# A change to a kernel

A Trainium2 kernel in raw Bass. Each change is traced through the code before it is run; then its result is given, and at the end why.

## The inputs

From the reference program:

~~~python
D_MODEL = 1024
BATCH = 1
SEQ = 512
DEPTH = 1
NSA_HEADS = 16
NSA_KV_GROUPS = 2
NSA_HEADS_PER_GROUP = NSA_HEADS // NSA_KV_GROUPS
NSA_HEAD_DIM = 64
CMP_BLOCK = 32
CMP_STRIDE = 16
CMP_HIDDEN = 256
SLC_BLOCK = 64
SLC_TOPN = 16
WINDOW = 512
Q_BLOCK = 128
ROPE_THETA = 500000.0
ROPE_DIM = NSA_HEAD_DIM // 4
FORCED_SCORE = 1.0e4
RET_HEADS = 8
RET_KEY_DIM = 64
RET_VAL_DIM = 128
RET_CHUNK = 128
RET_ROPE_THETA = 10000.0
D_FF = 2816
EPS = 1e-6
GN_EPS = 1e-5
NEG_INF = -1e30
NSA_Q_W = NSA_HEADS * NSA_HEAD_DIM
NSA_KV_W = NSA_KV_GROUPS * NSA_HEAD_DIM
NSA_GATE_W = 3 * NSA_HEADS
RET_QK_W = RET_HEADS * RET_KEY_DIM
RET_V_W = RET_HEADS * RET_VAL_DIM
IN_WIDTHS = (NSA_Q_W, NSA_KV_W, NSA_KV_W, NSA_KV_W, NSA_KV_W, NSA_KV_W, NSA_KV_W,
             NSA_GATE_W, RET_QK_W, RET_QK_W, RET_V_W, RET_V_W, 2 * D_MODEL)
D_IN = sum(IN_WIDTHS)
CHUNK = 64
D_MIX = D_MODEL
DIFF_HEADS = 4
DIFF_QK_DIM = 64
DIFF_V_DIM = 2 * DIFF_QK_DIM
DIFF_WIDTH = DIFF_HEADS * DIFF_V_DIM
def setup_inputs(seed=0):
    out = dict(first_inputs(seed))
    for name, value in second_inputs(seed + 1).items():
        if name != "x":
            out[name + "_2"] = value
    return out
def setup_inputs(seed=0):
    import zlib
    import numpy as np
    out = dict(_drawn_inputs(seed))
    spreads = {}
    factors = {'ffn1_norm': 5.458,
     'mix_norm': 4.074,
     'cmp_pos_emb': 3.727,
     'ret_gn_gain': 8.0,
     'ffn2_norm': 7.522,
     'final_norm': 2.933,
     'rel_bias_2': 3.162,
     'ada_b_2': 4.879,
     'norm_g_2': 3.673,
     'diff_q_norm_2': 8.0,
     'diff_k_norm_2': 8.0,
     'diff_lambda_2': 5.944,
     'diff_sub_norm_2': 4.576,
     'mla_q_a_norm_2': 8.0,
     'mla_kv_a_norm_2': 8.0,
     'w_uq_2': 3.551,
     'w_uk_2': 3.914,
     'mla_q_norm_2': 8.0,
     'mla_k_norm_2': 8.0}
    for name, (base, spread) in spreads.items():
        noise = np.random.default_rng([zlib.crc32(name.encode()), seed]).standard_normal(out[name].shape)
        drawn = base * np.exp(spread * noise) if base else spread * noise
        out[name] = __import__('jax').numpy.asarray(drawn.astype(out[name].dtype))
    for name, factor in factors.items():
        out[name] = (out[name] * factor).astype(out[name].dtype)
    return out
~~~

## The kernel

This version passes the check below. Parts that the changes do not touch are left out, as marked.

~~~python
from contextlib import ExitStack
import math
import numpy as np
import concourse.bass as bass
from concourse import mybir
F32 = mybir.dt.float32
F32R = mybir.dt.float32r
BF16 = mybir.dt.bfloat16
I32 = mybir.dt.int32
ALU = mybir.AluOpType
ACT = mybir.ActivationFunctionType
AX = mybir.AxisListType.X
P = 128
S = 512
D = 1024
KD = D // P
NT = S // P
# ... lines 18 to 23 left out
HEADS = 16
GROUPS = 2
DH = 64
NCMP = (S - 32) // 16 + 1
NCP = 32
NROW = 2 * NCP
RH = 8
SCALE = DH ** -0.5
# ... lines 32 to 52 left out
G_C, G_ADAB, G_MOD, G_EPS, G_GNEPS, G_MISC, G_RST = 64, 72, 96, 124, 125, 126, 132
# ... lines 54 to 56 left out
def constants():
# ... lines 58 to 85 left out
    for rep in range(4):
        for i, b in enumerate(STEP_BUCKET):
# ... lines 88 to 95 left out
    decay = np.where(d[None] >= 0, np.exp(np.maximum(d, 0)[None] * lg[:, None, None]), 0.0) * SCALE
    return c, decay.astype(np.float32)
def build(nc, A, out):
    ctx = ExitStack()
    with ctx:
        ctx.enter_context(nc.allow_non_contiguous_dma(reason="short vectors of one number a feature"))
        names = {}
        def sem(name):
            if name not in names:
                names[name] = ctx.enter_context(nc.semaphore(name))
            return names[name]
        base = [16512]
        def at(name, shape, dt, offset=None):
            size = int(np.prod(shape[1:])) * 4
            if offset is None:
                offset = base[0]
                base[0] += (size + 31) // 32 * 32
            assert offset + size <= 229344, (name, offset + size)
# ... lines 114 to 120 stand in the diff
        xg = at("xg", [P, KD, S], F32, base[0] - KD * S * 4)
        w_raw = [at(f"w_raw{i}", [P, 2048], F32) for i in range(2)]
        w_hi = [at(f"w_hi{i}", [P, 2048], F32R) for i in range(2)]
        w_lo = [at(f"w_lo{i}", [P, 2048], F32R) for i in range(2)]
# ... lines 125 to 142 left out
        swapped = [at(f"swapped{i}", [P, S], F32, ARENA + kb * KB) for i, kb in enumerate((94, 27, 90, 32))]
# ... lines 144 to 153 left out
        qT = at("qT", [P, KD, S], F32, N0)
        kv_c = at("kv_c", [P, 2, S], F32, N0 + 16 * KB)
        kv_s = at("kv_s", [P, 2, S], F32, N0 + 20 * KB)
        kz = at("kz", [P, 2, GROUPS, S], F32, N0 + 24 * KB)
        mask = at("mask", [P, S], F32, N0 + 32 * KB)
        vtok = at("vtok", [P, NT, 256], F32, N0 + 40 * KB)
        gates = at("gates", [P, NT, 48], F32, N0 + 44 * KB)
        T3 = at("T3", [P, 2, 16, NROW], F32, ARENA)
        w1 = at("w1", [P, 16, 256], F32, ARENA + 8 * KB + 256)
        w1v = [at(f"w1v{i}", [P, n, 256], F32, o) for i, (n, o) in enumerate(((8, ARENA + 84 * KB), (4, ARENA + 80 * KB), (4, N0 + 34 * KB)))]
# ... lines 164 to 177 left out
        Pm = [at(f"Pm{i}", [P, 2, S], F32, ARENA + (80 + 4 * i) * KB) for i in range(2)]
        PTm = [at(f"PTm{i}", [P, 2, S], F32, ARENA + (88 + 4 * i) * KB) for i in range(2)]
# ... lines 180 to 234 left out
        bias = at("bias", [P, NT, S], F32, ARENA + 40 * KB)
# ... lines 236 to 249 left out
        bank = [ctx.enter_context(nc.psum_tensor(f"bank{i}", [P, S], F32)) for i in range(8)]
# ... lines 251 to 317 left out
        q_hi = [part(f"q_hi{h}", kb) for h, kb in enumerate((24, 40, WH, WL))]
        k_hi = [part(f"k_hi{h}", kb) for h, kb in enumerate((26, 42, WH + 2, WL + 2))]
        q_rope = [part(f"q_rope{h}", kb) for h, kb in enumerate((28, 44, WH + 4, WL + 4))]
        kp_hi = [part(f"kp_hi{h}", kb) for h, kb in enumerate((30, 56, WH + 6, WL + 6))]
        KP_AT = (48, 50, 58, 94)
        kp = [part(f"kp{h}", kb, F32) for h, kb in enumerate(KP_AT)]
        kp_lo = [part(f"kp_lo{h}", kb) for h, kb in enumerate(KP_AT)]
# ... lines 325 to 327 left out
        for i, name in enumerate(names_in_order):
# ... lines 329 to 333 left out
        for s, (parts, kt, w) in enumerate(slabs):
# ... lines 335 to 358 left out
        pair_units = lambda hp, ts: [(hp, t, br) for t in ts for br in range(2)]
        second = pair_units(1, (3, 2, 1, 0))
        UNITS = pair_units(0, range(NT))
        UNITS += second[:2]
        for t in range(NT):
# ... lines 364 to 371 stand in the diff
        FULL_AT = {COMPRESSED: 0}
        for hp in range(1, 8):
            FULL_AT[max(u for u in range(U0) if UNITS[u][0] == hp)] = hp
        swap_buf = lambda r: swapped[r % 2 if r < 10 else r % 2 * 2 if r < 18 else 0 if r < 20 else 3]
        swap_of = lambda j: j if j < 10 else j - 1
        swap_used = {**{r: r - 1 for r in range(2, 10)}, **{r: r for r in range(12, 19)}, 19: 20}
        attended = lambda u: u + 1 - sum(1 for w in UNITS[:u + 1] if w[0] is None)
        @block.sync
        def _(sp):
            def load(dst, src, name):
                sp.dma_start(dst, src).then_inc(sem(name), 16)
# ... lines 383 to 388 left out
            for i in range(10):
                src = qT[:, i, :] if i < 8 else kv_s[:, i - 8, :]
# ... lines 391 to 396 left out
            def swap_halves(src, half, evacuated):
                r = count.get("swaps", 0)
                count["swaps"] = r + 1
                sp.wait_ge(acc_free, evacuated)
                if r in swap_used:
                    sp.wait_ge(sem("rope_done"), swap_used[r])
                for b in (0, 64):
                    for o in (0, half):
                        sp.dma_start(swap_buf(r)[b + o:b + o + half, :], src[b + half - o:b + 2 * half - o, :]).then_inc(sem(f"swap_landed{r % 2}"), 16)
            load(cst[:, 0:2 * P], A["consts"][:, 0:2 * P], "ident_landed")
            load_x(0)
            for s, (parts, kt, w) in enumerate(slabs):
# ... lines 409 to 419 left out
                if s >= 2:
                    sp.wait_ge(s_hi, s - 1)
                    sp.wait_ge(s_lo, s - 1)
                v = slab_view(w_raw[s % 2], s)
                for k0, k1, c0, c1, src in parts:
# ... lines 425 to 427 left out
                    sp.dma_start(dst, src).then_inc(s_raw[s % 2], 16)
                for tile in early.get(s - 3, []):
                    swap_halves(*tile)
                if 3 <= s < 19:
                    i = s - 3
                    if i >= 3:
                        sp.wait_ge(sem("ada_used"), i - 2)
                    load(ada_w[i % 3][:, :], wa[:, i // 2, 1536 * (i % 2):1536 * (i % 2) + 1536], f"ada_landed{i % 3}")
                if s == first_slab["qk"] + 1:
                    sp.wait_ge(acc_full, first_acc["qk"])
                    load(pos_tok[:, :], A["cmp_pos_emb"][0].rearrange("(c j) d -> c (j d)", j=2), "pos_tok_landed")
                    load(w1[:, :, :], A["cmp_k_w1"][0].rearrange("(c p) n -> p c n", p=P), "cmp_landed")
                    for i, n2 in enumerate(("cmp_k_w2", "cmp_v_w2")):
                        for dup in range(2):
                            load(w2[:, i, :, 64 * dup:64 * dup + 64], A[n2][0].rearrange("(c p) n -> p c n", p=P), "cmp_landed")
                if s == first_slab["qk"] + 3:
                    sp.wait_ge(sem("rs_ready"), 2)
# ... lines 445 to 448 left out
                        c0 += n
                if s == first_slab["zg"] + 1:
                    for i in range(2):
                        sp.wait_ge(sem(f"bias_stored{i}"), 128)
                    for h in range(4):
                        for t in range(NT):
                            if h:
                                sp.wait_ge(sem("nm_ready"), 80 + 4 * h - 3 + t)
                            else:
                                sp.wait_ge(sem("s_full"), U0 + 8)
                            load(bias[:, t, :], bias_dram[h, t * P:(t + 1) * P, :], f"bias_landed{t}")
                if s == first_slab["ffn1_up1"] + 3:
                    sp.wait_ge(sem("ada_used"), 16)
                    for i in range(2):
                        load(gate_b[32 * i:32 * i + 1, :], A["ada_b_2"][0:1, 2 * D + S * i:2 * D + S * i + S], "gate_b_landed")
                if s == first_slab["ffn1_down1"] + 4:
                    sp.wait_ge(sem("mod_rows_ready"), 3)
                    for j in range(6):
                        q = 32 * (j % 4)
                        load(mod_dram[j * S:(j + 1) * S].rearrange("(o n) -> o n", o=1), mod_rows[j // 4][q:q + 1, :], "mod_stored")
                if s == first_slab["ffn1_down1"] + 6:
                    sp.wait_ge(sem("mod_stored"), 16 * 6)
                    load(mod_turn[:, :], mod_dram[0:2 * D].rearrange("(k p) -> k p", p=P), "mod_landed")
                if s == first_slab["zg"] + 2:
                    sp.wait_ge(sem("nm_ready"), 84)
                    load(gate_row[:, :], mod_dram[2 * D:3 * D].rearrange("(o n) -> o n", o=1).broadcast_to([P, D]), "gate_landed")
                for pair, at_slab in enumerate((first_slab["rv"], first_slab["rv"], first_slab["rg"], first_slab["rg"] + 1)):
                    if s == at_slab:
                        if pair < 2:
                            sp.wait_ge(sem("o_free"), 8)
                        else:
                            sp.wait_ge(sem("r_m"), 8 * (pair - 1))
                        for h in (2 * pair, 2 * pair + 1):
                            load(dec[h % 4], A["decay"][h], f"dec_landed{h % 4}")
                if s == first_slab["ffn2_up0"] + 2:
                    sp.wait_ge(acc_full, first_acc["ffn2_up0"])
# ... lines 485 to 487 left out
            for i in range(2 * NT):
                cols, t = slice(i // NT * 512, i // NT * 512 + 512), i % NT
                sp.wait_ge(sem("osb_ready"), i + 1)
                sp.dma_start(out[0, t * P:(t + 1) * P, cols], osb[:, t, cols]).then_inc(sem("out_stored"), 16)
            sp.wait_ge(sem("out_stored"), 32 * NT)
        @block.gpsimd
# ... lines 494 to 503 stand in the diff
            pool.wait_ge(sem("hidden_ready"), 1)
            for i in range(16):
                t = i % 4
                pool.wait_ge(sem(f"bias_landed{t}"), 16 * (i // 4 + 1))
                pool.tensor_add(bias[:, t, :], bias[:, t, :], hidden[t]).then_inc(sem("bias_ready"), 1)
        count = {}
        def tick(ins, name):
            ins.then_inc(sem(name), 1)
            count[name] = count.get(name, 0) + 1
            return count[name]
        UNITS2 = [(kind, h, t) for kind in (1, 0) for h in range(4) for t in range(NT)]
# ... lines 515 to 523 left out
        def _(act):
# ... lines 525 to 545 left out
            def square(n, k):
# ... lines 547 to 549 left out
                if n == 3:
                    if k > 1:
                        act.wait_ge(sem("sqg_added"), max(1, k - 2))
                    act.activation(sqg[k % 2][:, :], x[:, k, :], ACT.Square, scale=col[:, G_ROOT + k:G_ROOT + k + 1]).then_inc(sem("nsqg"), 1)
                act.activation((sq_w if n == 2 else sq)[k % 2][:, :], x[:, k, :], ACT.Square).then_inc(sem("nsq"), 1)
                if n == 3:
                    act.activation(xg[:, k, :], x[:, k, :], ACT.Copy, scale=col[:, G_OUT + k:G_OUT + k + 1]).then_inc(sem("xg_ready"), 1)
            def high(n, k):
                act.wait_ge(acc_free, first_acc[("xT", "ffn1_down1", "wout")[n]] + k + 1)
                g = (G_F1, G_MIX, G_F2)[n] + k
                act.activation(h_hi[:, k, :], x[:, k, :], ACT.Copy, scale=col[:, g:g + 1]).then_inc(sem("h_hi_ready"), 1)
# ... lines 561 to 570 left out
            def deviation(n):
# ... lines 572 to 574 left out
                act.activation((std, std, std_w, rsf)[n][:, :], bank[5][:, :], ACT.Sqrt, bias=col[:, G_EPS:G_EPS + 1], scale=1.0 / D).then_inc(sem("nstd"), 1)
            def big_norm(n):
# ... lines 577 to 581 left out
                else:
                    act.wait_ge(sem("gmm"), 1)
                    act.activation(std[:, :], bank[4][:, :], ACT.Sqrt, bias=col[:, G_EPS2:G_EPS2 + 1], scale=1.0 / D).then_inc(sem("token_std"), 1)
# ... lines 585 to 591 left out
            def norm_square(src):
# ... lines 593 to 595 left out
                tick(act.activation(nsq[q % 4][:, :], src, ACT.Square), "ssq")
            def norm_sqrt(sums, batch, parts, scale):
# ... lines 598 to 600 left out
                ins = act.activation(std[parts, :], bank[5][parts, :], ACT.Sqrt, bias=col[parts, G_EPS:G_EPS + 1], scale=scale)
                tick(ins, "sstd")
# ... lines 603 to 610 left out
            for k in range(4, KD):
                act.wait_ge(sem("x_full"), k - 3)
                act.activation(h_hi[:, k, :], bank[k][:, :], ACT.Copy, scale=col[:, G_F1 + k:G_F1 + k + 1]).then_inc(sem("h_hi_ready"), 1)
# ... lines 614 to 616 left out
            for t in range(NT):
                act.activation(xsq[:, :], xin[:, t, :], ACT.Square, accum_out=xstat[:, 0, t:t + 1]).then_inc(sem("x_sums"), 1)
                act.wait_ge(sem("x_sums"), t + 1)
            act.activation(xstat[:, 1, :], xstat[:, 0, :], ACT.Sqrt, bias=col[:, G_EPS:G_EPS + 1], scale=1.0 / D).then_inc(sem("nstd"), 1)
            act.wait_ge(sem("cols_ready"), 2)
            act.activation(sc_f[:, :], col[:, G_C:G_C + KD], ACT.Silu).then_inc(sem("c_silu"), 1)
            def ffn(f, n):
                def gate(i, a):
                    if f == "ffn2" and a < first_acc["ffn2_down0"]:
                        prepare(i)
                    if i % 2 == 0:
                        m = count.get("act_gate", 0)
                        act.wait_ge(acc_free, a + 1)
                        tick(act.activation(silu[m % 2][:, :], silu[m % 2][:, :], ACT.Silu), "act_gate")
# ... lines 631 to 644 left out
            def signs(i):
# ... lines 646 to 648 left out
                act.activation(step_of(i)[:, :], posb, ACT.Sign, bias=tsig[:, b:b + 1]).then_inc(sem("sign_ready"), 1)
            def prepare(i):
                if i == 7:
                    act.wait_ge(sem("lam_sum"), 1)
                    act.activation(lamt[:, 2:4], bank[7][:, 0:2], ACT.Exp).then_inc(sem("lam_exp"), 1)
# ... lines 654 to 663 left out
            def vg(i, a):
                act.wait_ge(sem("rst_ready"), 1)
                act.wait_ge(acc_full, a + 1)
                act.activation(gates[:, i, :], bank[a % 4][:, 256:304], ACT.Sigmoid, scale=col[:, G_RST + i:G_RST + i + 1]).then_inc(sem("gates_ready"), 1)
            each_slab("vg", vg, 2)
            def exps(u, b, n, maps, scale):
                act.wait_ge(sem("nm_ready"), attended(u))
                if u >= 2:
                    act.wait_ge(sem("pt_full"), u - 1)
# ... lines 673 to 681 stand in the diff
                if u >= 2:
                    act.wait_ge(sem("pv_done"), attended(u - 2))
                for i in range(maps):
                    last = act.activation(PTm[u % 2][:, i, 0:n], bank[4 + i][:, 0:n], ACT.Copy)
                last.then_inc(sem("pt_evac"), 1)
# ... lines 687 to 693 stand in the diff
                act.activation(seen, seen, ACT.Exp, scale=SCALE).then_inc(sem("p_exp"), 1)
# ... lines 695 to 701 stand in the diff
            exps1(0)
            for u in range(U0):
                if u + 1 < U0:
                    exps1(u + 1)
                evac1(u)
                if u == 2:
                    act.wait_ge(sem("gelu_in"), 1)
                    act.activation(gl[1][:, :], gl[0][:, :], ACT.Tanh, scale=0.7978845608028654).then_inc(sem("gelu_tanh"), 1)
# ... lines 710 to 716 left out
            def value_rows(i, a):
# ... lines 718 to 722 left out
                for e in range(2):
                    ins = act.activation(rv[:, t, s * 256 + e * P:s * 256 + e * P + P], bank[a % 4][:, e * P:e * P + P], ACT.Copy,
                                         scale=col[:, G_RST + t:G_RST + t + 1], accum_out=rsum[:, t, e:e + 1])
# ... lines 726 to 729 left out
            def rg(i, a):
# ... lines 731 to 735 left out
                if i == 1:
                    act.wait_ge(sem("r_sums"), 1)
                    act.activation(rstd[:, :], bank[4][:, :], ACT.Sqrt, bias=col[:, G_GNEPS:G_GNEPS + 1], scale=1.0 / P).then_inc(sem("r_std"), 1)
# ... lines 739 to 751 left out
            def bias_out(t):
# ... lines 753 to 755 left out
                act.activation(bout[t % 2][:, :], bank[6 + t % 2][:, :], ACT.Copy, scale=1.0 / SCALE).then_inc(sem("bias_out"), 1)
# ... lines 757 to 820 left out
                act.activation(q_rope[h][own, :], qm[own, 4 + h // 2, :], ACT.Copy).then_inc(sem("head_hi"), 1)
                act.activation(kp_hi[h], kp[h], ACT.Copy).then_inc(sem("head_hi"), 1)
            def diff_values(i, a):
                if i == 0:
# ... lines 825 to 831 stand in the diff
                act.activation(dv[:, t, s * 256:(s + 1) * 256], bank[a % 4][:, 0:256], ACT.Copy, scale=col[:, G_RST + t:G_RST + t + 1]).then_inc(acc_free, 1)
                if i == 4:
                    for b in range(2):
                        act.wait_ge(sem(f"bias_stored{b}"), 128)
# ... lines 836 to 838 left out
            each_slab("cq", latent, 2, 1)
            each_slab("dqa", latent_squares, 2)
            each_slab("uq", key_squares, 6)
            each_slab("dkb", query_squares, 2)
            each_slab("ukv", rest_squares, 8)
            each_slab("dv", diff_values, 4)
            def head_out(i):
                act.wait_ge(sem("pv_done"), 64 + 4 * i + 4)
                act.activation((latent_out + diff_out)[i], bank[6 + i % 2][:, :], ACT.Copy).then_inc(sem("o_free"), 1)
            def weigh_second_map(v):
                u = U0 + v
                p1 = Pm[u % 2][:, 1, :]
                act.wait_ge(sem("sum_ready"), attended(u))
                act.activation(p1, p1, ACT.Copy, scale=mstat[:, u % 2, 7:8]).then_inc(sem("map1_ready"), 1)
            for v in range(len(UNITS2)):
# ... lines 854 to 860 stand in the diff
                    high_parts(2 + v // 2)
                if v >= 5 and v % 4 == 1:
                    head_out(v // 4 - 1)
            head_out(7)
# ... lines 865 to 879 left out
        def _(pe):
# ... lines 881 to 894 left out
            def mm3(o, l, r, first, last):
                pe.matmul(o, l[0], r[0], start=first, stop=False)
                pe.matmul(o, l[0], r[1], start=False, stop=False)
                return pe.matmul(o, l[1], r[0], start=False, stop=last)
# ... lines 899 to 910 left out
            def first_tiles(wh, wl, places, src, ready, between=None):
# ... lines 912 to 915 left out
                for k in range(KD):
# ... lines 917 to 919 left out
                    for i, (k0, cols) in enumerate(places):
# ... lines 921 to 940 left out
            def norm_sum(weights, quarter, start, stop, again=False):
# ... lines 942 to 945 left out
                if not again:
                    tick(ins, "smm")
            def widen(batch, quarter, row, n=1):
# ... lines 949 to 955 left out
                if n == 1:
                    c = 32 * (quarter % 2) + row
                    tick(pe.matmul(wide_bank(j)[:, :], pick[:, c:c + 1].to_broadcast([P, P]), rs_rows[quarter // 2][:, :], start=True, stop=True), "wide_full")
# ... lines 959 to 962 left out
                tick(ins, "wide_full")
# ... lines 964 to 1074 left out
            def compress(c, first=False, last=False):
                for i in range(2):
                    w = w1[:, c, :] if i == 0 else w1v[0][:, c, :] if c < 8 else w1v[c // 4 - 1][:, c % 4, :]
                    ins = pe.matmul(bank[7][64 * i:64 * i + NROW, 0:256], T3[:, i, c, :], w, start=first, stop=last)
# ... lines 1079 to 1093 left out
            def scores(u):
                hp, t, br = UNITS[u]
                if u >= 2:
                    pe.wait_ge(sem("p_exp"), u - 1)
                if hp is None:
                    pe.wait_ge(sem("rope_done"), 11)
                    for m in range(8):
                        ins = pe.matmul(bank[2 * (u % 2)][:, 2 * m * NCP:2 * (m + 1) * NCP], qT[:, m, t * P:(t + 1) * P],
                                        kcz[:, :, m // 4, :], start=True, stop=True)
# ... lines 1103 to 1112 stand in the diff
                if u:
                    pe.wait_ge(sem("pt_evac"), u)
                for i in range(maps):
                    if i:
                        pe.wait_ge(sem("p1_ready"), attended(u))
                    for b in range(blocks):
                        ins = pe.transpose(bank[4 + i][:, b * P:(b + 1) * P], Pm[u % 2][:, i, b * P:(b + 1) * P], ident)
                ins.then_inc(sem("pt_full"), 1)
# ... lines 1121 to 1127 stand in the diff
                for j in range(4):
                    ins = pe.transpose(bank[4][:, j * P:(j + 1) * P], sc[t % 2][:, 4 * j:4 * j + 4, :], ident)
                ins.then_inc(sem("pt_full"), 1)
            def values(u):
                hp, t, br = UNITS[u]
# ... lines 1133 to 1145 stand in the diff
                    if hp == 0:
                        pe.wait_ge(sem("pt_evac"), u + 1)
                    for t in range(NT):
                        for e in range(2):
                            h = 2 * hp + e
                            ins = pe.matmul(place(e, t), vcz[:, h % 4, hp // 4, :], pTc[:, t, h // 4, :], start=False, stop=t == NT - 1)
# ... lines 1152 to 1161 left out
            for u in range(U0):
                if u + 2 < U0:
# ... lines 1164 to 1167 left out
                if u < 2:
                    for c in (12 + 2 * u, 13 + 2 * u):
                        ins = compress(c, last=c == 15)
# ... lines 1171 to 1179 left out
            values(U0 - 1)
# ... lines 1181 to 1244 left out
            for m in range(KD):
                for i, src in enumerate(((a_hi, a_lo), (r_hi, r_lo))):
# ... lines 1247 to 1382 left out
            def values2(v):
# ... lines 1384 to 1391 left out
                ins.then_inc(sem("pv_done"), 1)
# ... lines 1393 to 1410 left out
            pe.wait_ge(sem("pt_evac"), U0 + len(UNITS2))
# ... lines 1412 to 1453 left out
        def _(dve):
            def done(ins, name="dve_seq"):
                dve.wait_ge(sem(name), tick(ins, name))
# ... lines 1457 to 1492 left out
            def add_square(n, k):
                s_, t_ = (sq_w, sqsum_w) if n == 2 else (sq, sqsum)
# ... lines 1495 to 1601 left out
            def prepare(m):
# ... lines 1603 to 1610 left out
                if m == 1:
# ... lines 1612 to 1615 left out
                    done(dve.tensor_scalar(lim, lim, 64.0, None, ALU.add))
                if m == 2:
                    a0, a1, a2, a3 = (z[:, :] for z in ang)
                    done(dve.tensor_scalar(a0, posb, cst[:, C_MISC + 1:C_MISC + 2], None, ALU.mult))
                    done(dve.tensor_scalar(a1, a0, 1.0 / (2 * math.pi), None, ALU.mult))
                    done(dve.tensor_scalar(a1, a1, 12582912.0, None, ALU.add))
                    done(dve.tensor_scalar(a1, a1, 12582912.0, None, ALU.subtract))
                    for part in TURN:
                        done(dve.scalar_tensor_tensor(a0, a1, -part, a0, ALU.mult, ALU.add))
                    done(dve.tensor_scalar(a1, a0, math.pi / 2, None, ALU.add))
                    done(dve.tensor_scalar(a2, a1, math.pi, -2 * math.pi, ALU.is_gt, ALU.mult))
# ... lines 1627 to 1630 left out
                if m == 3:
                    for q in range(4):
                        r = slice(32 * q, 32 * q + 32)
                        done(dve.tensor_scalar(thr[r, :], posb[r, q:S:4], cst[r, C_MISC:C_MISC + 1], None, ALU.add))
                if m == 4:
                    dve.wait_ge(sem("dcol_full"), 1)
                    done(dve.tensor_copy(dcol[:, :], bank[4][:, 0:4]))
                    done(dve.tensor_scalar(dsig[:, :], bank[4][:, 0:4], 0.5, None, ALU.mult))
                    for q in range(4):
                        r = slice(32 * q, 32 * q + 1)
                        done(dve.scalar_tensor_tensor(dsig[r, :], bank[4][r, 4:8], 0.5, dsig[r, :], ALU.mult, ALU.add))
                    done(dve.memset(wf[:, :], 0.0))
                    done(dve.memset(wsig[:, :], 0.0))
                    done(dve.tensor_scalar(tsig[:, :], thr[:, :], -1.0, 0.5, ALU.mult, ALU.add))
# ... lines 1645 to 1648 left out
                    for i, w in enumerate((wf, wsig)):
# ... lines 1650 to 1654 left out
                if m == 6:
                    done(dve.tensor_mul(col[:, G_ROOT:G_ROOT + KD], col[:, G_FIN:G_FIN + KD], col[:, G_FIN:G_FIN + KD]))
                    done(dve.tensor_scalar(col[:, G_ROOT:G_ROOT + KD], col[:, G_ROOT:G_ROOT + KD], EPS, None, ALU.add), "root_in")
                    done(dve.tensor_mul(col[:, G_OUT:G_OUT + KD], col[:, G_FIN:G_FIN + KD], col[:, G_MOD + 8:G_MOD + 16]), "gain_out")
                    done(dve.memset(col[:, G_EPS2:G_EPS2 + 1], EPS * EPS), "gain_out")
                if m == 5:
# ... lines 1661 to 1663 left out
                    done(dve.tensor_scalar(col[:, G_SUB:G_SUB + 1], col[:, G_SUB:G_SUB + 1], 1.0 - LAM_INIT, None, ALU.mult))
            step_at = [8]
            def steps(i):
# ... lines 1667 to 1669 left out
                tick(dve.tensor_scalar(step_of(i)[:, :], posb, thr[:, b:b + 1], None, ALU.is_ge), "step_ready")
# ... lines 1671 to 1675 left out
            def ffn(f, n):
                for half in range(2):
# ... lines 1678 to 1692 left out
                    if f == "ffn1" and half:
                        dve.wait_ge(sem("ada_full"), 1)
                        dve.wait_ge(sem("gate_b_landed"), 32)
                        tick(dve.tensor_copy(mod_rows[0][:, :], bank[7][:, :]), "mod_rows_ready")
                        for q in (0, 32):
                            tick(dve.tensor_add(mod_rows[1][q:q + 1, :], bank[6][q:q + 1, :], gate_b[q:q + 1, :]), "mod_rows_ready")
                    for m in range(KD):
                        free(dve.scalar_tensor_tensor(x[:, m, :], take()[:, :], 0.5, x[:, m, :], ALU.mult, ALU.add))
# ... lines 1701 to 1717 left out
            def rope_key(i):
                rope(kv_s[:, i, :], cosN, sinN,
                     [(kz[64 * e:64 * e + 64, i, g, :], (64 * g, 64 * g + 64)) for g in range(GROUPS) for e in range(2)])
            for j in range(12):
                scale_tile((qT[:, j, :] if j < 8 else (kv_c, kv_s)[(j - 8) // 2][:, j % 2, :]))
# ... lines 1723 to 1728 left out
                if j == 5:
                    dve.wait_ge(sem("mod_full"), 1)
                    done(dve.tensor_add(col[:, G_MOD:G_MOD + 16], bank[7][:, 32:48], col[:, G_ADAB:G_ADAB + 16]))
                    done(dve.scalar_tensor_tensor(col[:, G_MOD + 8:G_MOD + 16], col[:, G_MOD + 8:G_MOD + 16], 1.0, col[:, G_N2:G_N2 + 8], ALU.add, ALU.mult), "mod_ready")
                if 1 <= j <= 8:
                    rope(qT[:, j - 1, :], cosN, sinN, [(qT[:, j - 1, :], (0, P))])
# ... lines 1735 to 1739 left out
                if j >= 8 and j < 10:
                    i = j - 8
                    for g in range(GROUPS):
                        for odd in range(2):
                            q = slice(64 * g, 64 * g + 64)
                            tokens = kv_c[q, i, :].rearrange("p (n c two) -> p two c n", c=8, two=2)[:, odd, :, :]
                            for late in range(2):
                                blocks = T3[64 * odd:64 * odd + 64, i, 8 * late:8 * late + 8, NCP * g:NCP * g + NCMP]
                                place = posT[q, odd, 8 * late:8 * late + 8].unsqueeze(2).to_broadcast([64, 8, NCMP])
                                tick(dve.tensor_add(blocks, tokens[:, :, late:late + NCMP], place), "T3_ready")
                    if i:
                        tick(dve.memset(T3[:, :, :, NCMP:NROW:NCP], 0.0), "T3_ready")
# ... lines 1752 to 1754 left out
            for t in range(NT):
                dve.wait_ge(sem("gates_ready"), t + 1)
                scale_rows(vtok[:, t, :], t, 256)
# ... lines 1758 to 1761 left out
            done(dve.memset(mask[:, 0:S - P], 0.0))
            done(dve.tensor_copy(mask[:, S - P:S], cst[:, C_CAUS:C_CAUS + P]))
            def gelu_in():
# ... lines 1765 to 1767 left out
                done(dve.tensor_scalar(gl[0][:, :], gl[0][:, :], 0.044715, 1.0, ALU.mult, ALU.add))
                done(dve.tensor_mul(gl[0][:, :], gl[0][:, :], hid[:, :]), "gelu_in")
            def gelu_out():
                dve.wait_ge(sem("gelu_tanh"), 1)
                done(dve.scalar_tensor_tensor(hid[:, :], gl[1][:, :], 1.0, hid[:, :], ALU.add, ALU.mult), "hid_cmp_ready")
            def hidden_rows():
                dve.wait_ge(sem("hidT_full"), 1)
                for i in range(2):
                    turned = bank[7][:, 256:512].rearrange("p (c i g n) -> p c i g n", c=2, i=2, g=2)[:, :, i, :, 0:NCMP]
                    done(dve.tensor_scalar(hidT[:, :, i, :, 0:NCMP], turned, 0.5, None, ALU.mult), "dve_seq" if i else "hidT_ready")
# ... lines 1778 to 1796 left out
            def cmp_peaks(u, t):
                n = 8 * t + 8
                s_ = sc[t % 2][:, :, 0:n]
                add = cst[:, C_CADD + t * NCP:C_CADD + t * NCP + n].unsqueeze(1).to_broadcast([P, HEADS, n])
                dve.wait_ge(sem("s_full"), u + 1)
                if t >= 2:
                    dve.wait_ge(sem("pt_full"), UNITS.index((None, t - 2, None)) + 1)
                done(dve.tensor_add(s_, bank[2 * (u % 2)][:, :].rearrange("p (h n) -> p h n", h=HEADS)[:, :, 0:n], add))
                done(dve.reduce_max(sstat[:, 0, :], s_, AX))
                done(dve.tensor_sub(s_, s_, sstat[:, 0, :].unsqueeze(2).to_broadcast([P, HEADS, n])), "cmp_in")
            def cmp_weigh(u, t):
                n = 8 * t + 8
                s_ = sc[t % 2][:, :, 0:n]
                dve.wait_ge(sem("p_exp"), u + 1)
                if t == 0:
                    done(dve.tensor_mul(s_, s_, cst[:, C_CM01:C_CM01 + n].unsqueeze(1).to_broadcast([P, HEADS, n])))
                done(dve.reduce_sum(sstat[:, 1, :], s_, AX))
                if t == 0:
                    done(dve.tensor_scalar(sstat[:, 1, :], sstat[:, 1, :], 1e-20, None, ALU.max))
# ... lines 1816 to 1824 stand in the diff
                if hp is None:
                    if front is not None:
                        sums(front, 2)
                    cmp_peaks(u, t)
# ... lines 1829 to 1841 stand in the diff
            def pair_low(hp):
# ... lines 1843 to 1852 stand in the diff
            for u in range(U0):
                if UNITS[u][0] is None:
                    cmp_weigh(u, UNITS[u][1])
                else:
                    if u == U0 - 1:
# ... lines 1858 to 1876 left out
                if u + 2 < U0:
# ... lines 1878 to 1901 left out
            def centre(i):
# ... lines 1903 to 1906 left out
                tick(dve.scalar_tensor_tensor(v, rsum[:, t, :].unsqueeze(2).to_broadcast([P, 2, P]), -1.0 / P, v, ALU.mult, ALU.add), "rv_ready")
            def decays(i):
# ... lines 1909 to 1913 left out
                for e in range(2):
# ... lines 1915 to 1917 left out
                    tick(dve.tensor_mul(rS[2 * (i % 2) + e][:, 0:n], bank[4 + e][:, 0:n], dec[d][:, 0:n]), "r_m")
# ... lines 1919 to 1926 left out
            def spread_scale(half):
                dve.wait_ge(sem("r_wide"), half + 1)
                for q in range(4):
                    h = 4 * half + q
                    dve.wait_ge(sem("r_o"), h + 1)
                    done(dve.scalar_tensor_tensor(ro[:, h, :], ro[:, h, :], col[:, G_GN + h:G_GN + h + 1], bank[4 + q][:, :], ALU.mult, ALU.mult), "r_scaled")
# ... lines 1933 to 1937 left out
            for m in range(KD):
# ... lines 1939 to 1941 left out
                if m == 1:
                    dve.wait_ge(sem("r_std"), 1)
                    done(dve.reciprocal(rinv[:, :], rstd[:, :]), "r_inv")
# ... lines 1945 to 1982 left out
            def spread(what, i):
                if what == "k":
                    j = count.get("wide_used", 0)
                    dve.wait_ge(sem("wide_full"), j + 1)
                    done(dve.scalar_tensor_tensor(kp[i], ckr[:, 1, :], col[:, G_KP:G_KP + 1], wide_bank(j)[:, :], ALU.mult, ALU.mult))
# ... lines 1988 to 1992 left out
            def low_part(h, i):
# ... lines 1994 to 2003 left out
                tick(ins, "head_split")
            def evacuate(dst, t=None):
# ... lines 2006 to 2017 left out
                if slot == 3:
                    dve.wait_ge(sem("nstd"), 4)
                    done(dve.reciprocal(rsf[:, :], rsf[:, :]))
# ... lines 2021 to 2038 left out
                if slot == 27:
                    dve.wait_ge(sem("sign_ready"), 64)
                    for t in range(NT):
                        done(dve.tensor_scalar(hidden[t], posb, lim[:, t:t + 1], NEG, ALU.is_ge, ALU.mult), "hidden_ready" if t == 3 else "dve_seq")
# ... lines 2043 to 2072 left out
            def peaks2(v):
# ... lines 2074 to 2077 left out
                add = hidden[t] if kind else bias[:, t, :]
# ... lines 2079 to 2089 left out
                tick(dve.tensor_scalar(mstat[:, u % 2, 7:8], mstat[:, u % 2, 7:8], neglam, None, ALU.mult), "sum_ready")
            def weigh2(v):
# ... lines 2092 to 2096 left out
                    tick(dve.scalar_tensor_tensor(p0, p0, mstat[:, u % 2, 6:7], Pm[u % 2][:, 1, :], ALU.mult, ALU.add), "p_ready")
                    return
                sums(u, 1)
                dve.wait_ge(sem("sum_ready"), attended(u))
                tick(dve.tensor_scalar(p0, p0, mstat[:, u % 2, 6:7], None, ALU.mult), "p_ready")
# ... lines 2102 to 2163 left out
~~~

## The check

Each version is built for the chip and then run in the instruction-level simulator with its race detector on. The run must end, and the outputs must be finite and agree with the reference within bounds. A version can fail by a data race, a semaphore race, a deadlock, NaN or inf, wrong values, a read of memory that it has not written, or a refusal by the build. The simulator fills memory that was never written with NaN and refuses most reads of bytes that still belong to an earlier tile.

## Change 1, to the kernel above

~~~diff
--- before.py
+++ after.py
@@ -114,7 +114,7 @@
             return nc.alloc_sbuf_tensor_at(name, shape, dt, offset=offset)
         cst = at("cst", [P, C_END], F32)
         col = at("col", [P, G_END], F32)
-        mstat = at("mstat", [P, 2, 8], F32)
+        mstat = at("mstat", [P, 2, 16], F32)
         x = at("x", [P, KD, S], F32)
         h_hi = at("h_hi", [P, KD, S], F32R)
         h_lo = at("h_lo", [P, KD, S], F32R)
@@ -364,8 +364,12 @@
             UNITS += [second[2 + t], (None, t, None)]
         COMPRESSED = len(UNITS) - 1
         UNITS += second[6:]
+        BOTH = 2
         for hp in range(2, 8):
-            UNITS += pair_units(hp, range(NT))
+            UNITS += [(hp, t, BOTH) for t in range(2)] + pair_units(hp, range(2, NT))
+        branches = lambda br: (0, 1) if br == BOTH else (br,)
+        widths = lambda u: len(branches(UNITS[u][2])) * (UNITS[u][1] + 1) * P
+        span = lambda t, i: slice(i * (t + 1) * P, (i + 1) * (t + 1) * P)
         U0 = len(UNITS)
         score_bank = lambda u: bank[2 * (u % 2):2 * (u % 2) + 2] if u < U0 else bank[2 - 2 * (u % 2):4 - 2 * (u % 2)]
         FIRST = [min(u for u in range(U0) if UNITS[u][0] == hp) for hp in range(8)]
@@ -494,10 +498,11 @@
         def _(pool):
             def weigh(u):
                 hp, t, br = UNITS[u]
-                n, g0 = (t + 1) * P, 6 * hp + 1 + br
                 pool.wait_ge(sem("sum_ready"), attended(u))
-                p_ = Pm[u % 2][:, 0, 0:n]
-                pool.tensor_scalar(p_, p_, mstat[:, u % 2, 6:7], gates[:, t, g0:g0 + 1], ALU.mult, ALU.mult).then_inc(sem("p_ready"), 1)
+                for i, b in enumerate(branches(br)):
+                    p_, g0 = Pm[u % 2][:, 0, span(t, i)], 6 * hp + 1 + b
+                    ins = pool.tensor_scalar(p_, p_, mstat[:, u % 2, 8 * i + 6:8 * i + 7], gates[:, t, g0:g0 + 1], ALU.mult, ALU.mult)
+                ins.then_inc(sem("p_ready"), 1)
             for u in range(U0):
                 if UNITS[u][0] is not None:
                     weigh(u)
@@ -673,9 +678,11 @@
                 else:
                     act.wait_ge(sem("w1v_used"), u + 1)
                 for i in range(maps):
-                    last = act.activation(Pm[u % 2][:, i, 0:n], score_bank(u)[i][:, 0:n], ACT.Exp,
-                                          bias=mstat[:, u % 2, 2 + i:3 + i], scale=scale,
-                                          accum_out=mstat[:, u % 2, 4 + i:5 + i])
+                    for j in range(b):
+                        c, m = slice(j * n, j * n + n), 8 * j + i
+                        last = act.activation(Pm[u % 2][:, i, c], score_bank(u)[i][:, c], ACT.Exp,
+                                              bias=mstat[:, u % 2, 2 + m:3 + m], scale=scale,
+                                              accum_out=mstat[:, u % 2, 4 + m:5 + m])
                 last.then_inc(sem("p_exp"), 1)
             def evac(u, n, maps):
                 act.wait_ge(sem("pt_full"), u + 1)
@@ -687,7 +694,7 @@
             def exps1(u):
                 hp, t, br = UNITS[u]
                 if hp is not None:
-                    exps(u, 0, (t + 1) * P, 2, -1.0)
+                    exps(u, len(branches(br)), (t + 1) * P, 2, -1.0)
                     return
                 seen = sc[t % 2][:, :, 0:8 * t + 8]
                 act.wait_ge(sem("cmp_in"), t + 1)
@@ -695,7 +702,7 @@
             def evac1(u):
                 hp, t, br = UNITS[u]
                 if hp is not None:
-                    evac(u, (t + 1) * P, 2)
+                    evac(u, widths(u), 2)
                     return
                 act.wait_ge(sem("pt_full"), u + 1)
                 act.activation(pTc[:, t, :, :].rearrange("p j q -> p (j q)"), bank[4][:, :], ACT.Copy).then_inc(sem("pt_evac"), 1)
@@ -825,7 +832,7 @@
                     norm_sqrt(22, 1, slice(0, P), col[:, G_ADAB:G_ADAB + 1])
                     act.wait_ge(sem("rst_ready"), 2)
                 if i == 7:
-                    exps(U0, 0, S, 1, -1.0)
+                    exps(U0, 1, S, 1, -1.0)
                 act.wait_ge(acc_full, a + 1)
                 act.wait_ge(acc_free, a)
                 s, t = i // 4, i % 4
@@ -854,7 +861,7 @@
                 if UNITS2[v][0] == 0:
                     weigh_second_map(v)
                 if v + 1 < len(UNITS2):
-                    exps(U0 + 1 + v, 0, S, 2 - UNITS2[v + 1][0], -1.0)
+                    exps(U0 + 1 + v, 1, S, 2 - UNITS2[v + 1][0], -1.0)
                 evac(U0 + v, S, 1)
                 if v in (0, 2):
                     act.wait_ge(acc_full, first_acc["zg"])
@@ -1103,10 +1110,11 @@
                     ins.then_inc(sem("s_full"), 1)
                     return
                 n, g = (t + 1) * P, hp // 4
-                for e in range(2):
-                    r = slice(64 * e, 64 * e + 64)
-                    ins = pe.matmul(bank[2 * (u % 2) + e][:, 0:n], qT[r, hp, t * P:(t + 1) * P], kz[r, br, g, 0:n],
-                                    start=True, stop=True)
+                for i, b in enumerate(branches(br)):
+                    for e in range(2):
+                        r = slice(64 * e, 64 * e + 64)
+                        ins = pe.matmul(bank[2 * (u % 2) + e][:, span(t, i)], qT[r, hp, t * P:(t + 1) * P], kz[r, b, g, 0:n],
+                                        start=True, stop=True)
                 ins.then_inc(sem("s_full"), 1)
             def turn(u, blocks, maps):
                 pe.wait_ge(sem("p_ready"), attended(u))
@@ -1121,7 +1129,7 @@
             def turn1(u):
                 hp, t, br = UNITS[u]
                 if hp is not None:
-                    turn(u, t + 1, 2)
+                    turn(u, widths(u) // P, 2)
                     return
                 pe.wait_ge(sem("cmp_p"), t + 1)
                 pe.wait_ge(sem("pt_evac"), u)
@@ -1133,13 +1141,15 @@
                 place = lambda e, t: bank[6 + hp % 2][64 * e:64 * e + 64, t * P:(t + 1) * P]
                 if hp is not None:
                     pe.wait_ge(sem("pt_evac"), u + 1)
-                    if u >= 2 and (t, br) == (0, 0):
+                    if u >= 2 and t == 0 and br in (0, BOTH):
                         pe.wait_ge(sem("o_free"), hp - 1)
-                    c = 128 * br + 64 * (hp // 4)
-                    for b in range(t + 1):
-                        for e in range(2):
-                            ins = pe.matmul(place(e, t), vtok[:, b, c:c + 64], PTm[u % 2][:, e, b * P:(b + 1) * P],
-                                            start=u in FIRST and b == 0, stop=False)
+                    for i, branch in enumerate(branches(br)):
+                        c = 128 * branch + 64 * (hp // 4)
+                        for b in range(t + 1):
+                            k = i * (t + 1) + b
+                            for e in range(2):
+                                ins = pe.matmul(place(e, t), vtok[:, b, c:c + 64], PTm[u % 2][:, e, k * P:(k + 1) * P],
+                                                start=u in FIRST and k == 0, stop=False)
                     ins.then_inc(sem("pv_done"), 1)
                 if u in FULL_AT:
                     hp = FULL_AT[u]
@@ -1816,9 +1826,9 @@
                 done(dve.reciprocal(sstat[:, 2, :], sstat[:, 1, :]))
                 done(dve.tensor_mul(sstat[:, 2, :], sstat[:, 2, :], gates[:, t, 0:48:3]))
                 done(dve.tensor_mul(s_, s_, sstat[:, 2, :].unsqueeze(2).to_broadcast([P, HEADS, n])), "cmp_p")
-            def neg_scores(u, i, n, add, scale):
-                s_ = score_bank(u)[i][:, 0:n]
-                return dve.tensor_tensor_reduce(s_, s_, add, -scale, 3.0e38, ALU.add, ALU.min, mstat[:, u % 2, 2 + i:3 + i])
+            def neg_scores(u, i, n, add, scale, j=0):
+                s_, m = score_bank(u)[i][:, j * n:j * n + n], 8 * j + 2 + i
+                return dve.tensor_tensor_reduce(s_, s_, add, -scale, 3.0e38, ALU.add, ALU.min, mstat[:, u % 2, m:m + 1])
             def peaks(u):
                 hp, t, br = UNITS[u]
                 front = u - 1 if u and u != 4 and UNITS[u - 1][0] is not None else None
@@ -1829,13 +1839,19 @@
                     return
                 n = (t + 1) * P
                 dve.wait_ge(sem("s_full"), u + 1)
-                neg_scores(u, 0, n, mask[:, S - n:S], SCALE)
+                js = range(len(branches(br)))
+                for j in js:
+                    neg_scores(u, 0, n, mask[:, S - n:S], SCALE, j)
                 if front is not None:
                     sums(front, 2)
-                tick(neg_scores(u, 1, n, mask[:, S - n:S], SCALE), "nm_ready")
+                for j in js:
+                    ins = neg_scores(u, 1, n, mask[:, S - n:S], SCALE, j)
+                tick(ins, "nm_ready")
             def sums(u, maps):
                 dve.wait_ge(sem("p_exp"), u + 1)
-                tick(dve.reciprocal(mstat[:, u % 2, 6:6 + maps], mstat[:, u % 2, 4:4 + maps]), "sum_ready")
+                both = 2 if u < U0 and UNITS[u][2] == BOTH else 1
+                stat = mstat[:, u % 2, :].rearrange("p (j c) -> p j c", j=2)[:, 0:both, :]
+                tick(dve.reciprocal(stat[:, :, 6:6 + maps], stat[:, :, 4:4 + maps]), "sum_ready")
             def pair_high(hp):
                 dve.wait_ge(sem("pair_full"), hp + 1)
                 done(dve.tensor_copy(a_hi[:, hp, :], bank[6 + hp % 2][:, :]))
@@ -1843,10 +1859,11 @@
                 done(dve.tensor_sub(a_lo[:, hp, :], bank[6 + hp % 2][:, :], a_hi[:, hp, :]), "o_free")
             def weigh_second(u):
                 hp, t, br = UNITS[u]
-                g1 = 6 * hp + 4 + br
-                p_ = Pm[u % 2][:, 1, 0:(t + 1) * P]
                 dve.wait_ge(sem("sum_ready"), attended(u))
-                tick(dve.tensor_scalar(p_, p_, mstat[:, u % 2, 7:8], gates[:, t, g1:g1 + 1], ALU.mult, ALU.mult), "p1_ready")
+                for i, b in enumerate(branches(br)):
+                    p_, g1 = Pm[u % 2][:, 1, span(t, i)], 6 * hp + 4 + b
+                    ins = dve.tensor_scalar(p_, p_, mstat[:, u % 2, 8 * i + 7:8 * i + 8], gates[:, t, g1:g1 + 1], ALU.mult, ALU.mult)
+                tick(ins, "p1_ready")
             dve.wait_ge(sem("gates_ready"), 4)
             peaks(0)
             peaks(1)
~~~

### Trace

1. The diff, hunk by hunk.
 - `mstat` grows from [P,2,8] to [P,2,16].
 - `UNITS` for `hp` 2..7 becomes `[(hp,0,BOTH),(hp,1,BOTH)]` plus four ordinary units. `branches`, `widths` and `span` are new.
 - Pool `weigh`: one `tensor_scalar` per branch on `Pm`, with one `p_ready` for the unit.
 - ACT `exps`: `b` becomes a loop count. Bias columns are 2+8j+i and accumulator columns 4+8j+i, with one `p_exp`.
 - `exps1` and `evac1` use the new widths. The two later `exps` calls pass 1 instead of 0.
 - PE `scores`, `turn1` and `values` cover two spans in score banks 0..3, banks 4/5, and banks 6/7.
 - DVE `neg_scores`, `peaks`, `sums` and `weigh_second` cover both branches. `nm_ready`, `sum_ready` and `p1_ready` still rise once per unit.

2. Space. `mstat` grows by 64 bytes per partition, from 64 to 128. The lines that place the arena and the later tensors are left out, so the total cannot be formed; the growth is small.

3. Do the widths fit? At t=0, `span(0,0)` is 0:128 and `span(0,1)` is 128:256. At t=1 they are 0:256 and 256:512. `widths` gives 256 and 512, so `turn` gets 2 and 4 blocks. `Pm`, `PTm` and each bank hold 512 columns, so the largest case fits exactly.

4. Does the second `start=True` in `scores` harm the first span? Both spans share bank 2*(u%2)+e. By the Trainium skill's PSUM page, `first_mm` clears the status bits of the bank and quadrants, not data. Neither span accumulates later, so the first span's values stay. Adjacent matmuls with different `e` use different row groups but also different banks.

5. Does `values` start its group once? For hp=2, t=0, `u in FIRST and k == 0` is true only for i=0, b=0, once for each `e`. The two `e` write partitions 0:64 and 64:128, which are separate quadrants. Branch 1 has k=1 at t=0 and adds. At t=1 the unit is not in `FIRST`; its columns have clear bits, so its first matmul overwrites and the later ones add. The `o_free` wait now tests `t == 0 and br in (0, BOTH)`, so it still covers each first unit from u=2 on.

6. Statistics columns. For j=1 the bias columns are 10 and 11, the sums 12 and 13, and the reciprocals 14 and 15. `neg_scores` writes 10/11 before `nm_ready`; `exps` waits `attended(u)` and writes 12/13. `sums` waits `p_exp >= u+1`, then views the slot as (2,8) and writes 6:8 of each half. Readers wait `sum_ready`. Nothing in columns 8..15 is read before it is written; for ordinary units and the second attention only half 0 is used.

7. Is reuse of a `mstat` slot ordered? `neg_scores(u)` follows `s_full(u)`; PE issued those scores after `p_exp >= u-1`, so `exps(u-2)` has read its bias columns. `sums(u)` follows `p_exp(u)`, and `exps(u)` waits `pt_full >= u-1`, which needs unit u-2's transposes and hence its `p_ready` and `p1_ready`. Pool's increment sits on the second of two instructions; each core takes its own share of both in sequence, and completion needs all eight cores. No conflict shows here.

8. The unit count. Before the change there are 8*8 = 64 attended units plus 4 with `hp` None, so U0 = 68. Now six pairs have 6 units each instead of 8: attended = 16 + 36 = 52, and U0 = 56. `attended(u)`, `FIRST`, `FULL_AT` and `U0` follow. Do literal counts of per-unit semaphores follow too?

9. `head_out` waits `act.wait_ge(sem("pv_done"), 64 + 4 * i + 4)`. The 64 is the old number of attended units: `values` increments `pv_done` once per attended unit, and `values2` ends with `ins.then_inc(sem("pv_done"), 1)` for each of 32 units in `UNITS2`. The total was 96, which is exactly what `head_out(7)` asks. It is now 52+32 = 84. The literal is not altered by the diff.

10. The ACT loop by hand. For v=0..4 `head_out` is not called. At v=5, ACT has issued `exps(U0+6)` and `evac(U0+5)`, and then calls `head_out(0)`, waiting for 68. Before, `pv_done` could reach 64+6 = 70 there. Now six second-attention units give 52+6 = 58. Reaching 68 needs sixteen of them, through v=15. Unit 15 needs exponentials and evacuation by ACT, which sits behind this wait on the same in-order stream. PE cannot supply those increments without ACT: `turn` needs weighed maps, which come from `exps`, and `PTm` is filled only by ACT's `evac`. ACT therefore stops for ever at v=5.

11. Could a left-out line add further `pv_done` increments? The passing total of 96 matches the literal for the last head, with one per unit, and the step of four per head in the one wait matches four tiles. `evac` itself waits `pv_done >= attended(u-2)`, the same count of one per unit. The printed lines leave no surplus of ten at v=5.

12. The sync queue has the same kind of literal: `sp.wait_ge(sem("nm_ready"), 80 + 4 * h - 3 + t)`. Here 80 was 64 plus the 16 units of kind 1. Now the total is 52+32 = 84, while h=3, t=3 asks for 92, and h=2, t=0 asks for 85. At h=1, t=0, 81 needs v=28, though the bias block awaited belongs to v=20. These loads precede later weight slabs and the output stores on sync, so that queue stalls too. `sp.wait_ge(sem("nm_ready"), 84)` has the same stale base.

13. Weighing. The fused units themselves are consistent on the printed lines, and the stale thresholds are too high, so they block rather than let a reader through early. The stall is certain on every schedule once the second attention is reached: ACT in `head_out(0)` waiting for `pv_done` 68, and sync waiting for `nm_ready` 81 and above. No earlier failure follows from the printed code; a space refusal cannot be excluded because the placement lines are left out. The forecast is a deadlock.

Verdict before the run: it deadlocks (chance of passing: 3 in 100).

### Result

The version deadlocked.

~~~text
DeadlockException: Deadlock detected!
simulate(): machine quiescent with 40 timeline(s) still parked — deadlock:
  core 0 I-1135: parked on SemWait { wait: SyncWait { sync_type: semaphore, id: 136, ant_name: Some("bias_landed0"), wait_mode: sem_ge_imm, wait_value: Some(32), wait_reg: None }, receive_overhead_ns: 35 }
  core 0 I-11513: parked on SemWait { wait: SyncWait { sync_type: semaphore, id: 163, ant_name: Some("p_exp"), wait_mode: sem_ge_imm, wait_value: Some(64), wait_reg: None }, receive_overhead_ns: 29 }
[cut]
~~~

## Trying a fix

Steps 8 to 12 found this. `bias_landed0` at 32 is Pool's wait at i=4, behind sync's `nm_ready` 81. `p_exp` at 64 fits step 10: ACT stopped after `exps(U0+6)`, the 63rd increment. All three stale bases must follow `attended(U0 - 1)`, now 52.

~~~diff
--- before.py
+++ after.py
@@ -458,5 +458,5 @@
                         for t in range(NT):
                             if h:
-                                sp.wait_ge(sem("nm_ready"), 80 + 4 * h - 3 + t)
+                                sp.wait_ge(sem("nm_ready"), attended(U0 - 1) + 16 + 4 * h - 3 + t)
                             else:
                                 sp.wait_ge(sem("s_full"), U0 + 8)
@@ -475,5 +475,5 @@
                     load(mod_turn[:, :], mod_dram[0:2 * D].rearrange("(k p) -> k p", p=P), "mod_landed")
                 if s == first_slab["zg"] + 2:
-                    sp.wait_ge(sem("nm_ready"), 84)
+                    sp.wait_ge(sem("nm_ready"), attended(U0 - 1) + 20)
                     load(gate_row[:, :], mod_dram[2 * D:3 * D].rearrange("(o n) -> o n", o=1).broadcast_to([P, D]), "gate_landed")
                 for pair, at_slab in enumerate((first_slab["rv"], first_slab["rv"], first_slab["rg"], first_slab["rg"] + 1)):
@@ -851,5 +851,5 @@
             each_slab("dv", diff_values, 4)
             def head_out(i):
-                act.wait_ge(sem("pv_done"), 64 + 4 * i + 4)
+                act.wait_ge(sem("pv_done"), attended(U0 - 1) + 4 * i + 4)
                 act.activation((latent_out + diff_out)[i], bank[6 + i % 2][:, :], ACT.Copy).then_inc(sem("o_free"), 1)
             def weigh_second_map(v):
~~~

With base 52, `head_out(0)` asks 56, `head_out(7)` asks 84, and the bias loads ask 69 to 80, so each wait meets the same second-attention unit as before the change. The failed run was built and reached the second attention, which speaks for the space and the fused units. The main risk is another stale count on a left-out line, or a value fault or race hidden behind the stall. Chance of passing: 80 in 100.

The patched version passed the check.

The pass confirms that the three derived bases end the stall and that no later fault stops the simulated run; the patched version was not run on a chip. The patch cures the fault and gives up nothing of the fused units. No hunk was tested alone. Hunk 2's 72 adds no order, since the bias loads ahead of it on sync already ask up to 80. Its old 84 equals the new total of `nm_ready`, so the printed lines do not show that this wait would block by itself; the word "must" in the fix is shown by the code only for the bias loads and `head_out`.

## Why change 1 failed

A wait above the number of increments that can come before it never passes. The rule comes from the code: `pv_done` and `nm_ready` rise once per attended unit. Before the change the literals 64, 80 and 84 agreed with `attended(U0 - 1)` of 64. The wait on sync breaks the rule by itself: it asks for 29 second-attention units, while unit v=20 needs that bias block. The semaphores are real, so a chip would hang too.

The trace in hindsight. The forecast was right. Steps 8 to 10 decided it, and they hold. Step 12's second fault, on sync, fits the park on `bias_landed0` but is not proved by it, since the stall on ACT would likely leave the same park; it follows from the code, and its 81, 85 and 92 recount correctly. One sentence of step 5 is false: the `o_free` test does not cover every first unit from u=2 on, because pair 1 opens with `(1, 3, 0)` and `t == 0` does not match it. This was so before the change and is harmless, since `hp - 1` is 0 for that pair. Step 2's space doubt is settled: the version built and ran with the larger `mstat`. Step 11 rested partly on left-out lines, and the result agrees with it. That the fused units compute right values is shown by the patched version only in the simulator.

To carry over. When a change alters how many units increment a semaphore, recount every wait on it across all engines, including literals that the diff leaves alone, and compare each with the most increments possible before it.
